# A change to a kernel

A Trainium2 kernel in raw Bass. Each change is traced through the code before it is run; then its result is given, and at the end why.

## The inputs

From the reference program:

~~~python
D_MODEL = 1024
BATCH = 1
SEQ = 256
DEPTH = 2
GRID_W = 64
CTX_LEN = 256
HEAD_DIM = 64
A_HEADS = 4
A_VDIM = 2 * HEAD_DIM
A_WIDTH = A_HEADS * A_VDIM
B_HEADS = 8
B_KV_HEADS = 2
B_REP = B_HEADS // B_KV_HEADS
B_WIDTH = B_HEADS * HEAD_DIM
A_Q_COLS = A_HEADS * 2 * HEAD_DIM
A_K_COLS = A_HEADS * 2 * HEAD_DIM
A_V_COLS = A_WIDTH
B_Q_COLS = B_HEADS * HEAD_DIM
B_K_COLS = B_KV_HEADS * HEAD_DIM
B_V_COLS = B_KV_HEADS * HEAD_DIM
IN_COLS = A_Q_COLS + A_K_COLS + A_V_COLS + B_Q_COLS + B_K_COLS + B_V_COLS
IN_SPLITS = (A_Q_COLS,
             A_Q_COLS + A_K_COLS,
             A_Q_COLS + A_K_COLS + A_V_COLS,
             A_Q_COLS + A_K_COLS + A_V_COLS + B_Q_COLS,
             A_Q_COLS + A_K_COLS + A_V_COLS + B_Q_COLS + B_K_COLS)
MIX_WIDTH = A_WIDTH + B_WIDTH
CONV_WIDTH = 3
MLP_HIDDEN = 4 * D_MODEL
ROPE_THETA = 10000.0
ROPE_FREQS = HEAD_DIM // 4
Q_BLOCK = 128
N_EVEN = (DEPTH + 1) // 2
N_ODD = DEPTH // 2
N_MOD = 6
EPS = 1e-6
DEPTH_2 = 1
def setup_inputs(seed=0):
    out = dict(first_inputs(seed))
    for name, value in second_inputs(seed + 1).items():
        if name != "x":
            out[name + "_2"] = value
    return out
def setup_inputs(seed=0):
    import zlib
    import numpy as np
    out = dict(_drawn_inputs(seed))
    spreads = {}
    factors = {'diff_lambda': 8.0,
     'diff_subln_g': 8.0,
     'q_norm_g': 8.0,
     'k_norm_g': 8.0,
     'conv_b': 8.0,
     'moba_q_gain_2': 5.832,
     'moba_k_gain_2': 4.59,
     'ffn_norm_g_2': 8.0,
     'peer_w_q_2': 3.982,
     'peer_sub_keys_2': 3.956,
     'peer_u_2': 4.364,
     'peer_v_2': 3.966}
    for name, (base, spread) in spreads.items():
        noise = np.random.default_rng([zlib.crc32(name.encode()), seed]).standard_normal(out[name].shape)
        drawn = base * np.exp(spread * noise) if base else spread * noise
        out[name] = __import__('jax').numpy.asarray(drawn.astype(out[name].dtype))
    for name, factor in factors.items():
        out[name] = (out[name] * factor).astype(out[name].dtype)
    return out
~~~

## The kernel

This version passes the check below. Parts that the changes do not touch are left out, as marked.

~~~python
from contextlib import ExitStack, contextmanager
import numpy as np
import concourse.bass as bass
from concourse import mybir
F32 = mybir.dt.float32
F32R = mybir.dt.float32r
U32 = mybir.dt.uint32
ALU = mybir.AluOpType
ACT = mybir.ActivationFunctionType
AX_X = mybir.AxisListType.X
P = 128
T = 256
D = 1024
KC = D // P
RING = 4
TRIP = 8
UNIT = 1024
# ... lines 18 to 46 left out
STAGES = [("ada0", EARLY_ADA), *FRONT, ("ada_late", LATE_ADA - MID_ADA), ("attn_out", 8), ("mlp0", 64),
          ("conv_in", 24), ("conv_out", 8), ("mlp1", 64), ("in2_qk", 16), ("in2_v", 12), ("in2_gates", 24),
          ("ret_out", 8), ("moba_out", 4), ("out2", 8), ("peer_q", 16), ("peer_keys", 2),
          ("peer_u", N_EXP), ("peer_v", N_EXP)]
FIRST_UNIT = {}
N_UNITS = 0
for _name, _n in STAGES:
    FIRST_UNIT[_name] = N_UNITS
    N_UNITS += _n
LATE_UNIT = [FIRST_UNIT[f"ada_mid{_n}"] + _k for _n in range(N_PROJ) for _k in range(len(late_after(_n)))]
LATE_UNIT += [FIRST_UNIT["ada_late"] + _k for _k in range(LATE_ADA - MID_ADA)]
PROJ_UNIT = [FIRST_UNIT[f"proj{_n}"] for _n in range(N_PROJ)]
SPLIT_STAGES = (*(f"ada_mid{_n}" for _n in range(N_PROJ)), "ada_late", "mlp0", "conv_in", "mlp1", "in2_qk", "in2_v", "in2_gates", "peer_q", "peer_u", "peer_v")
# ... lines 60 to 64 left out
for _name, _n in (("c", 16), ("ada_b0", 48), ("ada_b1", 48), ("ln_g", 32), ("ln_b", 32), ("mix_g", 8),
                  ("ffn_g", 8), ("conv_w", 24), ("conv_b", 8), ("subln_g", 1), ("qn_g", 1), ("kn_g", 1),
# ... lines 67 to 86 left out
    def add(self, k=1):
        self.n += k
        return self.now()
# ... lines 90 to 92 left out
def rolled(eng, trips, counts):
    was = {c: c.n for c, _ in counts}
    with eng.Fori(0, trips) as i:
        for c, per in counts:
            c.i, c.per = i, per
        yield i
        for c, per in counts:
            assert c.n - was[c] == per, (c.n, was[c], per)
    for c, per in counts:
        c.i, c.n = None, was[c] + per * trips
def build(nc, stream, x_t, ctx_t, params, consts, decay, lam_in, rel_bias, onehot, dist_mask, bias_rows, out):
    with ExitStack() as ctx:
# ... lines 105 to 113 left out
        ring = sb("ring", [P, RING, UNIT])
        ring_hi = sb("ring_hi", [P, RING, UNIT], F32R)
# ... lines 116 to 127 left out
        ring_lo = rounded("ring_lo", "ring", [P, RING, UNIT])
# ... lines 129 to 136 left out
        def param(name, k=0, n=1):
            a = PARAM[name] + k
            return par[:, a:a + n]
# ... lines 140 to 175 left out
        conv_z = area(0, 24, T)
        conv_u = area(6144, KC, T + 2)
        conv_y = area(8208, KC, T)
# ... lines 179 to 220 left out
        ps = ctx.enter_context(nc.psum_tensor("ps", [P, 8, 512], F32))
# ... lines 222 to 226 left out
        hi_ready = sem("hi_ready")
        lo_ready = [sem(f"lo_ready{s}") for s in range(RING)]
        units_begun = sem("units_begun")
        full = [sem(f"full{b}") for b in range(8)]
        emptied = [sem(f"emptied{b}") for b in range(8)]
# ... lines 232 to 255 left out
        mix_ready = sem("mix_ready")
# ... lines 257 to 278 left out
        mark = {}
        def at_trip(i, per, value):
            return value if i is None else i * per + value
        def unit_hi(act, u, i=None):
            s = u % RING
            act.wait_ge(landed[s], at_trip(i, 16 * TRIP // RING, 16 * (u // RING + 1)))
            act.activation(ring_hi[:, s, :], ring[:, s, :], ACT.Copy).then_inc(hi_ready, 1)
# ... lines 286 to 292 left out
        def _(pe):
# ... lines 294 to 357 left out
            def early_rows(g):
                b = EARLY_BANKS[g]
                start_fill(b)
                for k4 in range(4):
                    w = unit(FIRST_UNIT["ada0"] + 4 * g + k4)
# ... lines 363 to 594 left out
            pe.wait_ge(mix_ready, 1)
            def out_tiles(stage, src, mark_name, to_norm=False):
                for n in range(KC):
# ... lines 598 to 601 left out
                    k_tile(FIRST_UNIT[stage] + n, lambda kc: src[:, kc, :], 4 + n % 2)
                mark[mark_name] = (fills[4].n, fills[5].n)
# ... lines 604 to 634 left out
            def mlp(l):
                u0 = FIRST_UNIT[f"mlp{l}"]
                def up(j_static, u, i=None, first=False):
                    h_tile(u, h_hi_1, 4 + j_static % 2, i, first)
                def down(j_static, u, i=None, first=False, last=False):
                    w_hi, w_lo = split_unit(u, i)
                    j = j_static % 2
                    pe.wait_ge(hid_hi_ready, n_hid.add())
                    if first:
                        for b in range(4):
                            start_fill(b)
                    rows_in(u, i, w_hi, w_lo, hid_hi[:, j, :], hid_lo[:, j, :], hid_lo_ready, n_hid.now(), first, last)
                    if last:
                        for b in range(4):
                            fills[b].add()
                up(0, u0, first=True)
                up(1, u0 + 1)
                down(0, u0 + 2, first=True)
                with rolled(pe, 7, [(fills[4], 2), (fills[5], 2), (n_hid, 4)]) as i:
                    for j in range(1, 5):
                        up(j + 1, u0 + 1 + 2 * j, i)
                        down(j, u0 + 2 + 2 * j, i)
                for j in (29, 30):
                    up(j + 1, u0 + 1 + 2 * j)
                    down(j, u0 + 2 + 2 * j)
                down(31, u0 + 63, last=True)
            layer_norm(half_summed=True)
            wait_h()
            mlp(0)
            layer_norm()
            wait_h()
            with rolled(pe, 3, [(fills[4], 4), (fills[5], 4)]) as i:
                for n in range(8):
                    h_tile(FIRST_UNIT["conv_in"] + n, h_hi_1, 4 + n % 2, i, n == 0)
            mark["conv_gb"] = (fills[4].n, fills[5].n)
            pe.wait_ge(mix_ready, 2)
            out_tiles("conv_out", conv_y, "conv_out", to_norm=True)
            layer_norm(half_summed=True)
            wait_h()
            mlp(1)
# ... lines 675 to 680 left out
            with rolled(pe, 2, [(fills[4], 4), (fills[5], 4)]) as i:
                for n in range(8):
                    h_tile(FIRST_UNIT["in2_qk"] + n, h_hi_2, 4 + n % 2, i, n == 0)
            u = FIRST_UNIT["in2_v"]
# ... lines 685 to 690 left out
            def gate_tile(n, bank=None):
                h_tile(FIRST_UNIT["in2_gates"] + n, h_hi_2, 4 + n % 2 if bank is None else bank)
# ... lines 693 to 700 left out
            mark["gates"] = (fills[4].n, fills[5].n)
# ... lines 702 to 760 left out
            pe.wait_ge(mix_ready, 3)
            out_tiles("ret_out", ret, "ret_out")
            pe.wait_ge(mix_ready, 4)
            for n in range(4):
                w = unit(FIRST_UNIT["moba_out"] + n)
# ... lines 766 to 775 left out
            mark["moba_out"] = (fills[4].n, fills[5].n)
            pe.wait_ge(mix_ready, 5)
# ... lines 778 to 780 left out
            with rolled(pe, 2, [(fills[4], 4), (fills[5], 4)]) as i:
                for n in range(8):
                    h_tile(FIRST_UNIT["peer_q"] + n, h_hi_3, 4 + n % 2, i, n == 0)
            pe.wait_ge(emptied[4], fills[4].now())
            pe.wait_ge(emptied[5], fills[5].now())
            for un in range(2):
                w = unit(FIRST_UNIT["peer_keys"] + un)
# ... lines 788 to 799 left out
            def peer_u_tile(n, i=None):
                h_tile(FIRST_UNIT["peer_u"] + n, h_hi_3, 4 + n % 2, i)
            with rolled(pe, FIRST_GATED // 8, [(fills[4], 4), (fills[5], 4)]) as i:
# ... lines 803 to 815 left out
            mark["ungated"] = (fills[4].n, fills[5].n)
# ... lines 817 to 839 left out
            def expert_rows(e, i=None, last=False):
                u = FIRST_UNIT["peer_v"] + e
# ... lines 842 to 860 left out
            mark["experts"] = [fills[b].n + 1 for b in range(4)]
            for e in range(8):
                expert_rows(e)
            with rolled(pe, N_EXP // 8 - 2, []) as i:
# ... lines 865 to 869 left out
        def _(act):
            drains = {4: Count(), 5: Count()}
# ... lines 872 to 877 left out
            act.activation(cact[:, :, :], param("c", 0, 16).rearrange("p (k c) -> p k c", c=2),
# ... lines 879 to 883 left out
            def drain(b, dst, func=ACT.Copy, n=T, **kw):
                act.wait_ge(full[b], drains[b].add())
# ... lines 886 to 890 left out
            drains[4].add()
            drains[5].add()
# ... lines 893 to 910 left out
            for n in range(N_PROJ):
                for k in late_after(n):
                    unit_hi(act, LATE_UNIT[k])
                t = tile_done(n)
                if t is not None:
                    b = 4 + t % 2
                    drains[b].add()
                    if t <= 2:
                        act.wait_ge(full[b], drains[b].now())
# ... lines 920 to 923 left out
            for k in range(MID_ADA, MID_ADA + 4):
                unit_hi(act, LATE_UNIT[k])
            def ada_hi(q):
                if q < (LATE_ADA - MID_ADA) // 2:
                    for k in range(MID_ADA + 2 * q, MID_ADA + 2 * q + 2):
                        unit_hi(act, LATE_UNIT[k])
            n_nmax = Count()
            def attention(n_maps, exp_of, evac_of, between=None):
                for m in range(n_maps + 1):
                    if m < n_maps:
                        act.wait_ge(nmax_ready, n_nmax.add())
                        exp_of(m)
                    if m >= 1:
                        k = m - 1
                        b = 4 + k % 2
                        act.wait_ge(full[b], drains[b].add())
                        evac_of(k, b)
                    if between is not None:
                        between(m)
            def exp_a(m):
                for i in range(2):
                    c = 2 * (m % 2) + i
                    act.activation(ps[:, c, :], ps[:, c, :], ACT.Exp, bias=nmax[:, c:c + 1], scale=SCALE,
                                   accum_out=sums[:, c:c + 1]).then_inc(exp_ready, 1)
            def exp_b(m):
                c = m % 4
                act.activation(ps[:, c, :], ps[:, c, :], ACT.Exp, bias=nmax[:, c:c + 1], scale=SCALE,
                               accum_out=sums[:, c:c + 1]).then_inc(exp_ready, 1)
            def evac_ab(k, b):
                hd, qt = divmod(k, 2)
                act.activation(attn_t[:, hd % 2, :, qt * P:(qt + 1) * P],
                               ps[:, b, :].rearrange("p (a b) -> p a b", a=4), ACT.Copy).then_inc(emptied[b], 1)
            attention(8, exp_a, evac_ab, lambda m: ada_hi(m + 2))
            def between_b(m):
                ada_hi(m + 11)
                if m == 1:
                    act.wait_ge(o_ready, 1)
                    act.activation(sq[:, 0:4, :], o_a, ACT.Square).then_inc(squared, 1)
                if m == 5:
                    roots(8)
            attention(16, exp_b, evac_ab, between_b)
            for n in range(KC):
                drain(4 + n % 2, branch[:, n, :], ACT.Identity, scale=mod[0][:, G1 + n, 0:1])
            n_centred = Count()
            def square_halves(src, ready, count):
                for half in range(2):
                    c = slice(4 * half, 4 * half + 4)
                    act.wait_ge(ready, count.add())
                    act.activation(sq[:, c, :], src[:, c, :], ACT.Square).then_inc(squared, 1)
            def norm_square():
                square_halves(zc, centred, n_centred)
                roots(T)
            def half_h(scale, bias_, h_hi):
                act.wait_ge(normed, n_norm.add())
                for kc in range(4, KC):
                    kw = {} if bias_ is None else {"bias": bias_[:, kc:kc + 1]}
                    m = act.activation(h[:, kc, :], zc[:, kc, :], ACT.Identity, scale=scale[:, kc:kc + 1], **kw)
                m.then_inc(act_step, 1)
                act.wait_ge(act_step, n_act_step.add())
                act.activation(h_hi[:, 4:8, :], h[:, 4:8, :], ACT.Copy).then_inc(h_act, 1)
            def mlp(l):
                u0 = FIRST_UNIT[f"mlp{l}"]
                def hidden(j):
                    b = 4 + j % 2
                    act.wait_ge(full[b], drains[b].add())
                    act.activation(hid[:, j % 2, :], ps[:, b, 0:T], ACT.Relu).then_inc(emptied[b], 1)
                    act.wait_ge(emptied[b], drains[b].now())
                    act.activation(hid2[:, j % 2, :], hid[:, j % 2, :], ACT.Square).then_inc(hid_ready, 1)
                with rolled(act, HID_TILES // 4, [(drains[4], 2), (drains[5], 2)]) as i:
                    for j in range(4):
                        hidden(j)
                        unit_hi(act, u0 + 2 * j + 2, i)
                        unit_hi(act, u0 + 2 * j + 3, i)
            def first_hi(stage):
                for n in range(2):
                    unit_hi(act, FIRST_UNIT[stage] + n)
            def split_and_drain(stage, n, dst, func=ACT.Copy, i=None, ahead=True):
                if ahead:
                    unit_hi(act, FIRST_UNIT[stage] + n + 2, i)
                drain(4 + n % 2, dst, func)
            first_hi("mlp0")
            norm_square()
            half_h(gs, bs, h_hi_1)
# ... lines 1007 to 1017 stand in the diff
            norm_square()
            half_h(gs, bs, h_hi_1)
            mlp(1)
            norm_square()
            act.wait_ge(block1_done, 1)
            act.dma_start(dec, decay).then_inc(dec_in, 16)
            n_resid = Count()
            square_halves(resid, block1_done, n_resid)
            roots(T)
            half_h(param("mix_g", 0, 8), None, h_hi_2)
            with rolled(act, 2, [(drains[4], 4), (drains[5], 4)]) as i:
                for n in range(8):
                    split_and_drain("in2_qk", n, zz[:, i * 8 + n, :], i=i)
            act.wait_ge(emptied[5], drains[5].now())
            act.activation(sq, zz[:, 8:16, :], ACT.Square).then_inc(squared, 1)
            for n in range(2, 12):
                unit_hi(act, FIRST_UNIT["in2_v"] + n)
            first_hi("in2_gates")
            def gate_drain(n, func=ACT.Copy, bank=None):
                if n < 22:
                    unit_hi(act, FIRST_UNIT["in2_gates"] + n + 2)
                drain(4 + n % 2 if bank is None else bank, zz[:, 16 + n, :], func)
            roots(512, 2)
            gate_drain(0, ACT.Silu)
            roots(512)
            gate_drain(1, ACT.Silu)
            roots(512)
            for n in range(2, 8):
                gate_drain(n, ACT.Silu)
            gate_drain(8)
            act.wait_ge(centred, n_centred.add())
            act.activation(sq, zc, ACT.Square).then_inc(squared, 1)
            gate_drain(9)
            for f in range(4):
                roots(512)
                gate_drain(10 + f)
            gate_drain(14)
            gate_drain(15)
            def exp_m(m):
                hd, qt = divmod(m, 2)
                nk = P * (qt + 1)
                c, b = m % 2, m % 4
                act.activation(ps[:, b, 0:nk], ps[:, b, 0:nk], ACT.Exp, bias=nmax[:, c:c + 1],
                               accum_out=sums[:, c:c + 1]).then_inc(exp_ready, 1)
            def evac_m(k, b):
                hd, qt = divmod(k, 2)
                nt = qt + 1
                act.activation(m_attn_t[:, hd % 2, 0:nt, qt * P:(qt + 1) * P],
                               ps[:, b, 0:nt * P].rearrange("p (a b) -> p a b", a=nt), ACT.Copy).then_inc(emptied[b], 1)
            attention(16, exp_m, evac_m, lambda m: gate_drain(16 + m // 2, bank=4) if m % 2 == 0 and m < 16 else None)
            for n in range(KC):
                drain(4 + n % 2, y_a[:, n, :])
                if n in (1, 3):
                    c = slice(24 + 4 * (n - 1), 32 + 4 * (n - 1))
                    act.activation(zz[:, c, :], zz[:, c, :], ACT.Sigmoid).then_inc(gate_exp, 1)
            for n in range(KC):
                drain(4 + n % 2, y_b[:, n, :])
            for n in range(KC):
                drain(4 + n % 2, branch[:, n, :])
            first_hi("peer_q")
            square_halves(resid, block1_done, n_resid)
            roots(T)
            half_h(param("ffn_g", 0, 8), None, h_hi_3)
            with rolled(act, 1, [(drains[4], 4), (drains[5], 4)]) as i:
                for n in range(8):
                    split_and_drain("peer_q", n, qp[:, i * 8 + n, :], i=i)
            for n in range(8, 16):
                split_and_drain("peer_q", n, qp[:, n, :], ahead=n < 14)
            first_hi("peer_u")
            with rolled(act, FIRST_GATED // 8, [(drains[4], 4), (drains[5], 4)]) as i:
                for n in range(8):
                    split_and_drain("peer_u", n, act_e[:, i * 8 + n, :], ACT.Gelu, i=i)
            act.wait_ge(topk_done, 1)
            for tt in range(2):
                act.activation(found[tt][:, 2, :], found[tt][:, 2, :], ACT.Exp).then_inc(gate_exp, 1)
            for n in range(FIRST_GATED // 8 * 8, FIRST_GATED):
                split_and_drain("peer_u", n, act_e[:, n, :], ACT.Gelu)
            def expert_hi(e, i=None, row=None):
                if e >= 3:
                    unit_hi(act, FIRST_UNIT["peer_v"] + e, i)
                act.activation(e_hi[:, e % 4, :], act_e[:, e if row is None else row, :], ACT.Copy).then_inc(e_hi_ready, 1)
            for k in range(GATED_UNITS):
# ... lines 1100 to 1102 left out
                unit_hi(act, FIRST_UNIT["peer_u"] + n + 2)
                act.wait_ge(full[b], drains[b].add())
# ... lines 1105 to 1112 left out
            unit_hi(act, FIRST_UNIT["peer_v"] + 2)
# ... lines 1114 to 1116 left out
            with rolled(act, N_EXP // 8 - 1, []) as i:
                for e in range(8):
                    expert_hi(8 + e, i, i * 8 + 8 + e)
            for tt in range(2):
                act.wait_ge(full[2 * tt + 1], mark["experts"][2 * tt + 1])
# ... lines 1122 to 1126 left out
        def _(dve):
            steps = Count()
            reads = {b: Count() for b in (0, 1, 2, 3, 6, 7)}
            def step(ins):
                ins.then_inc(dve_step, 1)
                steps.add()
            def settle():
                dve.wait_ge(dve_step, steps.now())
# ... lines 1135 to 1144 left out
            step(dve.tensor_scalar(gsub, param("subln_g"), 1.0 - LAM_INIT, None, ALU.mult))
            step(dve.tensor_scalar(mqg, param("mq_g"), SCALE, None, ALU.mult))
# ... lines 1147 to 1161 left out
            def late_columns(row, with_heads=False):
# ... lines 1163 to 1168 left out
                step(dve.tensor_tensor(mod[l][:, at:at + 4, :], ps[:, 7, 0:8].rearrange("p (a b) -> p a b", b=2),
                                       param(f"ada_b{l}", at, 4).unsqueeze(2).broadcast_to([P, 4, 2]), ALU.add))
# ... lines 1171 to 1233 left out
            def rope_products(t):
# ... lines 1235 to 1243 left out
                if t <= 2:
                    g = param("qn_g") if t < 2 else param("kn_g")
# ... lines 1246 to 1383 left out
            dve.sem_inc(mix_ready, 1)
            late_row()
            late_columns(LATE_ADA // 4 - 1)
            def wait_branch(name):
                dve.wait_ge(emptied[4], mark[name][0])
                dve.wait_ge(emptied[5], mark[name][1])
            def fold(ln, md, sc, sh):
                g, b = param("ln_g", 8 * ln, 8), param("ln_b", 8 * ln, 8)
# ... lines 1392 to 1407 left out
                m.then_inc(h_own, 1)
                dve.wait_ge(h_own, n_h_own.add())
                dve.tensor_copy(h_hi[:, 0:4, :], h[:, 0:4, :]).then_inc(h_dve, 1)
                dve.wait_ge(h_dve, n_h_own.n + 2)
                dve.tensor_tensor(h_lo[:, 0:4, :], h[:, 0:4, :], h_hi[:, 0:4, :], ALU.subtract)
                dve.wait_ge(h_act, n_hact.add())
                dve.tensor_tensor(h_lo[:, 4:8, :], h[:, 4:8, :], h_hi[:, 4:8, :],
                                  ALU.subtract).then_inc(h_lo_ready, 1)
            def centre():
                filled(6)
                for c in (slice(0, 4), slice(4, 8)):
                    dve.tensor_tensor(zc[:, c, :], z[:, c, :], spread(ps[:, 6, 0:T], 4),
                                      ALU.subtract).then_inc(centred, 1)
            n_cent, n_hact, n_h_own = Count(), Count(), Count()
            n_hact.add(2)
            def layer_norm(to_h):
                centre()
                dve.wait_ge(centred, n_cent.add(2))
                dve.sem_inc(emptied[6], 1)
                normalise(variance(7, T), zc, to_h)
                if to_h:
                    half_h(gs, bs, h_hi_1)
                    for kc in range(KC):
                        step(dve.tensor_scalar(resid[:, kc, :], zc[:, kc, :], ga_[:, kc:kc + 1], ba_[:, kc:kc + 1],
                                               ALU.mult, ALU.add))
                    settle()
            def normalise(k, src, to_h=True):
                r = spread(inverse_root(k, T), 4)
                dve.tensor_tensor(zc[:, 4:8, :], src[:, 4:8, :], r, ALU.mult).then_inc(normed if to_h else dve_step, 1)
                if not to_h:
                    steps.add()
                step(dve.tensor_tensor(zc[:, 0:4, :], src[:, 0:4, :], r, ALU.mult))
                settle()
            def mixer_norm(l, name):
                fold(2 * l, l, SC2, SH2)
                for half in range(2):
                    for b in (4, 5):
                        dve.wait_ge(emptied[b], mark[name][b - 4] - 2 * (1 - half))
                    if half == 0:
                        settle()
                    c = slice(4 * half, 4 * half + 4)
                    dve.tensor_tensor(z[:, c, :], branch[:, c, :], resid[:, c, :], ALU.add).then_inc(summed, 1)
                layer_norm(True)
            def mlp_norm(l):
                if l == 0:
                    fold(1, 1, SC1, SH1)
                    settle()
                for n in range(KC):
                    b = n // 2
                    if n % 2 == 0:
                        filled(b)
                    m = dve.scalar_tensor_tensor(out=z[:, n, :], in0=ps[:, b, (n % 2) * T:(n % 2 + 1) * T],
                                                 scalar=mod[l][:, G2 + n, 0:1], in1=resid[:, n, :],
                                                 op0=ALU.mult, op1=ALU.add)
                    if n % 4 == 3:
                        m.then_inc(summed, 1)
                    elif n % 2 == 1:
                        m.then_inc(emptied[b], 1)
                dve.wait_ge(summed, 4 * l + 4)
                dve.sem_inc(emptied[1], 1)
                dve.sem_inc(emptied[3], 1)
                layer_norm(l == 0)
            n_hid = Count()
            def split_hidden(u0):
                def hidden(j):
                    dve.wait_ge(hid_ready, n_hid.add())
                    dve.tensor_copy(hid_hi[:, j % 2, :], hid2[:, j % 2, :]).then_inc(hid_hi_ready, 1)
                    dve.wait_ge(hid_hi_ready, n_hid.now())
                    dve.tensor_tensor(hid_lo[:, j % 2, :], hid2[:, j % 2, :], hid_hi[:, j % 2, :],
                                      ALU.subtract).then_inc(hid_lo_ready, 1)
                with rolled(dve, 7, [(n_hid, 4)]) as i:
                    for j in range(4):
                        hidden(j)
                        unit_lo(dve, u0 + 2 * j + 2, i)
                for j in range(28, 32):
                    hidden(j)
                    if j < 31:
                        unit_lo(dve, u0 + 2 * j + 2)
            mixer_norm(0, "attn_out")
            split_hidden(FIRST_UNIT["mlp0"])
# ... lines 1488 to 1509 stand in the diff
            for kc in range(KC):
                m = dve.tensor_scalar(resid[:, kc, :], zc[:, kc, :], param("ln_g", 24 + kc), param("ln_b", 24 + kc),
                                      ALU.mult, ALU.add)
                if kc % 4 == 3:
                    m.then_inc(block1_done, 1)
            n_b1 = Count()
            def rms_norm(g, h_hi):
                dve.wait_ge(block1_done, n_b1.add(2))
                normalise(variance(6, T), resid)
                half_h(param(g, 0, 8), None, h_hi)
            rms_norm("mix_g", h_hi_2)
            for v in range(3):
                for tt in range(2):
                    dst = rv[:, tt, 512 * v:512 * (v + 1)] if v < 2 else mv[:, tt, :]
                    filled(tt)
                    dve.tensor_copy(dst, ps[:, tt, :]).then_inc(emptied[tt], 1)
            flat_z = zz.rearrange("p a b -> p (a b)")
            def norm_mqk(f, inverse):
                dst = flat_z[:, 2048 + 512 * f:2048 + 512 * (f + 1)]
                step(dve.scalar_tensor_tensor(out=dst, in0=dst, scalar=mqg if f < 2 else param("mk_g"), in1=inverse,
                                              op0=ALU.mult, op1=ALU.mult))
            scaled_by_roots((6, 7, 6, 7), norm_mqk)
            for f in range(4):
                rope(6 + f % 2, zz[:, 2 * f:2 * f + 2, :], 2, "cos_1d", "sin_1d")
            dve.sem_inc(qk_ready, 1)
            dve.wait_ge(dec_in, 16)
            def ret_copy(hd):
                b = 6 + hd % 2
                filled(b)
                dve.tensor_copy(ret[:, hd, :], ps[:, b, 0:T]).then_inc(emptied[b], 1)
            for hd in range(8):
                b = hd % 4
                filled(b)
                dve.tensor_tensor(sdec[:, hd % 2, :], ps[:, b, 0:DEC], dec[:, hd, :], ALU.mult).then_inc(sdec_ready, 1)
                dve.wait_ge(sdec_ready, hd + 1)
                dve.sem_inc(emptied[b], 1)
                if hd >= 1:
                    ret_copy(hd - 1)
            ret_copy(7)
            dve.wait_ge(emptied[7], reads[7].n)
            dve.sem_inc(o_ready, 1)
            flat_r, flat_c = ret.rearrange("p a b -> p (a b)"), zc.rearrange("p a b -> p (a b)")
            for f in range(4):
                filled(6 + f % 2)
                c = slice(512 * f, 512 * (f + 1))
                dve.tensor_tensor(flat_c[:, c], flat_r[:, c], ps[:, 6 + f % 2, :], ALU.subtract).then_inc(
                    emptied[6 + f % 2], 1)
            dve.wait_ge(emptied[7], reads[7].n)
            dve.sem_inc(centred, 1)
            n_cent.add()
            wait_branch("gates")
            def norm_ret(f, inverse):
                c = slice(512 * f, 512 * (f + 1))
                step(dve.tensor_tensor(flat_c[:, c], flat_c[:, c], inverse, ALU.mult))
                settle()
                step(dve.tensor_tensor(flat_r[:, c], flat_c[:, c], flat_z[:, 4096 + 512 * f:4096 + 512 * (f + 1)],
                                       ALU.mult))
            scaled_by_roots((6, 7, 6, 7), norm_ret)
            settle()
            dve.sem_inc(mix_ready, 1)
            def max_m(m):
                hd, qt = divmod(m, 2)
                nk = P * (qt + 1)
                filled(m % 4)
                dve.tensor_reduce(nmax[:, m % 2:m % 2 + 1], ps[:, m % 4, 0:nk], AX_X, ALU.max,
                                  negate=True).then_inc(nmax_ready, 1)
            def norm_m(m):
                nk = P * (m % 2 + 1)
                c = m % 2
                dve.wait_ge(exp_ready, n_exp.add())
                step(dve.reciprocal(inv[:, c:c + 1], sums[:, c:c + 1]))
                settle()
                dve.tensor_scalar(m_attn[:, c, 0:nk], ps[:, m % 4, 0:nk], inv[:, c:c + 1], None,
                                  ALU.mult).then_inc(attn_ready, 1)
                dve.wait_ge(attn_ready, n_at.add())
                dve.sem_inc(emptied[m % 4], 1)
            def values_m(hd):
                if hd % 2 == 0:
                    return
                jt = hd // 2
# ... lines 1590 to 1594 left out
            dve.sem_inc(mix_ready, 1)
# ... lines 1596 to 1600 left out
            dve.tensor_tensor(merged, y_a, y_b, ALU.add).then_inc(mix_ready, 1)
            for half in range(2):
                for b in (4, 5):
                    dve.wait_ge(emptied[b], mark["out2"][b - 4] - 2 * (1 - half))
# ... lines 1605 to 1702 left out
            n_u[0].n, n_u[1].n = mark["ungated"]
# ... lines 1704 to 1715 left out
            def expert_lo(e, i=None, row=None):
# ... lines 1717 to 1719 left out
                if e % 2 == 0:
                    unit_lo(dve, FIRST_UNIT["peer_v"] + e, i)
# ... lines 1722 to 1731 left out
            with rolled(dve, N_EXP // 8 - 1, []) as i:
                for e in range(8):
                    expert_lo(8 + e, i, i * 8 + 8 + e)
            for tt in range(2):
                dve.wait_ge(full[2 * tt], mark["experts"][2 * tt])
                dve.tensor_copy(rows_out[:, tt, 0:512], ps[:, 2 * tt, :]).then_inc(dve_rows, 1)
        @block.gpsimd
        def _(pool):
            def units_lo(stage, trips, which=range(TRIP)):
                with pool.Fori(0, trips) as i:
                    for n in which:
                        unit_lo(pool, FIRST_UNIT[stage] + n, i)
# ... lines 1744 to 1747 left out
            unit_lo(pool, FIRST_UNIT["mlp0"])
            units_lo("mlp0", 8, odd)
            units_lo("conv_in", 3)
            unit_lo(pool, FIRST_UNIT["mlp1"])
            units_lo("mlp1", 8, odd)
            units_lo("in2_qk", 6)
            for n in range(20, 24):
                unit_lo(pool, FIRST_UNIT["in2_gates"] + n)
# ... lines 1756 to 1766 left out
                    sp.wait_ge(units_begun, r * RING + (s + 2 - RING))
                    load(r * RING + s, s)
            for v in range(N_UNITS // RING * RING, N_UNITS):
                sp.wait_ge(units_begun, v + 2 - RING)
                load(v, v % RING)
            for tt in range(2):
                sp.wait_ge(dve_rows, tt + 1)
                sp.dma_start(out[tt, :, 0:512], rows_out[:, tt, 0:512]).then_inc(stored, 16)
def _constants():
    c = np.zeros((P, N_CONST), np.float32)
    def put(name, a):
        c[:, CONST[name]:CONST[name] + a.shape[1]] = a
    put("ident", np.eye(P))
    put("mean_d", np.full((P, P), 1.0 / D))
    put("mean_64", np.kron(np.eye(2), np.full((HEAD, HEAD), 1.0 / HEAD)))
    put("mean_128", np.full((P, P), 1.0 / P))
    f = np.arange(HEAD)
    def rotation(half):
        r = np.zeros((HEAD, HEAD))
        first = f % (2 * half) < half
        r[f[first], f[first] + half] = -1.0
        r[f[~first], f[~first] - half] = 1.0
        return np.kron(np.eye(2), r).T
    put("rot_2d", rotation(HEAD // 4))
    put("rot_1d", rotation(HEAD // 2))
    put("pair", np.concatenate([np.tile(np.eye(2), (2, 1)), np.zeros((P - 4, 2))]))
    put("flip", np.eye(P)[::-1])
    put("iota", np.tile(np.arange(P), (P, 1)))
    put("iota16", np.tile(np.arange(TOPK), (P, 1)))
    t = np.arange(T)
    nf = HEAD // 4
    inv_freq = np.float32(10000.0) ** (-np.arange(nf, dtype=np.float32) / nf)
    where = np.stack([t // 64, t % 64]).astype(np.float32)
    ang = (where[f // 32] * inv_freq[f % nf][:, None]).astype(np.float32)
    put("cos_2d", np.tile(np.cos(ang), (2, 1)))
    put("sin_2d", np.tile(np.sin(ang), (2, 1)))
    half = HEAD // 2
    inv = np.float32(10000.0) ** (-np.arange(half, dtype=np.float32) / half)
    ang = (t[None].astype(np.float32) * inv[f % half][:, None]).astype(np.float32)
    put("cos_1d", np.tile(np.cos(ang), (2, 1)))
    put("sin_1d", np.tile(np.sin(ang), (2, 1)))
    return c
def _decay():
    log_g = np.log1p(-np.exp2(-5.0 - np.arange(8)))
    rel = np.arange(T)[None, :] - np.arange(P)[:, None]
    d = np.where(rel[:, None, :] >= 0, np.exp(np.maximum(rel, 0)[:, None, :] * log_g[None, :, None]), 0.0) * SCALE
    return np.concatenate([d, d[:, :, 0:P]], axis=2).astype(np.float32)
def _distances():
    import math
    dist = 255 - np.arange(DIST)
    n = np.maximum(dist, 0)
    nf = np.maximum(n, 1).astype(np.float32)
    large = 16 + (np.log(nf / np.float32(16)) / np.float32(math.log(2048 / 16)) * np.float32(16)).astype(np.int32)
    bucket = np.where(n < 16, n, np.minimum(large, 31))
    onehot = (np.arange(32)[:, None] == bucket[None]).astype(np.float32)
    mask = np.where(dist < 0, np.float32(MASKED), np.float32(0.0))
    return onehot, np.tile(mask, (8, 1)).astype(np.float32)
def _units(a):
    def tiles(w):
        return w.reshape(KC, P, -1, P).transpose(2, 1, 0, 3).reshape(-1, P, UNIT)
    def wide(w):
        return w.reshape(4, 2, P, -1, 512).transpose(3, 0, 2, 1, 4).reshape(-1, P, UNIT)
    def mlp(w1, w2):
        up, down = tiles(w1), w2.reshape(HID_TILES, P, UNIT)
        body = np.stack([up[1:], down[:-1]], axis=1).reshape(-1, P, UNIT)
        return [up[:1], body, down[-1:]]
    w = a["attn_w_in"][0]
    aq, ak, v, bq, bk, bvw = np.split(w, [512, 1024, 1536, 2048, 2176], axis=1)
    bq = bq.reshape(D, 2, 4, HEAD).transpose(0, 2, 1, 3).reshape(D, 512)
    wo = a["attn_w_out"][0]
    wo_b = wo[512:].reshape(2, 4, HEAD, D).transpose(1, 0, 2, 3).reshape(512, D)
    w2 = a["w_in_2"][0]
    rq, rk, rvw, rg, mq, mk, mvw, ga, gb = np.split(w2, np.cumsum([512, 512, 1024, 1024, 512, 512, 512, 1024]), axis=1)
    gate_b, gate_c, xv = np.split(a["conv_w_in"][0], 3, axis=1)
    keys = a["peer_sub_keys_2"][0].reshape(16, N_EXP, P)
    u = a["peer_u_2"][0].reshape(N_EXP, N_EXP, KC, P)
    proj = np.concatenate([tiles(bq), tiles(bk), tiles(aq), tiles(ak), wide(v), tiles(bvw)])
    ada = np.concatenate([wide(a["ada_w"][0]), wide(a["ada_w"][1])])
    late = ada[EARLY_ADA:]
    front = [part for n in range(N_PROJ) for part in (proj[n:n + 1], late[late_after(n).start:late_after(n).stop])]
# ... lines 1847 to 1853 stand in the diff
        tiles(a["w_out_2"][0]), tiles(a["peer_w_q_2"][0]),
        keys.transpose(2, 0, 1).reshape(P, 2, UNIT).transpose(1, 0, 2),
        u.transpose(1, 3, 2, 0).reshape(N_EXP, P, UNIT),
        a["peer_v_2"][0].reshape(N_EXP, N_EXP, UNIT).transpose(1, 0, 2),
    ]
def _params(a):
    def cols(v):
        return np.ascontiguousarray(v).reshape(-1, P).T
    twice = lambda v: np.tile(v.reshape(-1), 2).reshape(P, 1)
    c = np.stack([a["c"][0], a["c_ctx"]], axis=-1).reshape(KC, P, 2).transpose(1, 0, 2).reshape(P, 16)
    parts = [c, cols(a["ada_b"][0]), cols(a["ada_b"][1]), cols(a["ln_g"]), cols(a["ln_b"]), cols(a["mix_norm_g_2"]),
             cols(a["ffn_norm_g_2"]), cols(a["conv_w"]), cols(a["conv_b"]), a["diff_subln_g"].reshape(P, 1),
             twice(a["q_norm_g"]), twice(a["k_norm_g"]), twice(a["moba_q_gain_2"]), twice(a["moba_k_gain_2"])]
    return np.ascontiguousarray(np.concatenate(parts, axis=1))
def kernel(**inputs):
    import concourse.bacc as bacc
    from concourse.bass_utils import run_bass_kernel_spmd
    a = {k: np.asarray(v) for k, v in inputs.items()}
    parts = _units(a)
    stream = np.empty((N_UNITS, P, UNIT), np.float32)
    at = 0
    for p in parts:
        stream[at:at + len(p)] = p
        at += len(p)
    assert at == N_UNITS
    def features(v):
        return np.ascontiguousarray(v.reshape(T, KC, P).transpose(2, 1, 0))
    onehot, dist_mask = _distances()
    arrays = {
        "stream": stream, "x_t": features(a["x"]), "ctx_t": features(a["ctx"]), "params": _params(a),
        "consts": _constants(), "decay": _decay(),
        "lam_in": np.ascontiguousarray(np.broadcast_to(a["diff_lambda"], (P, 4, HEAD))),
        "rel_bias": np.ascontiguousarray(a["rel_bias_2"]), "onehot": onehot, "dist_mask": dist_mask,
    }
    nc = bacc.Bacc("TRN2", target_bir_lowering=False, num_devices=1)
    args = [nc.dram_tensor(n, v.shape, F32, kind="ExternalInput").ap() for n, v in arrays.items()]
    bias_rows = nc.dram_tensor("bias_rows", (8, DIST), F32).ap()
    out = nc.dram_tensor("out", (2, P, D), F32, kind="ExternalOutput").ap()
    build(nc, *args, bias_rows, out)
    r = run_bass_kernel_spmd(nc, [arrays], core_ids=[0])
    y = r.results[0]["out"]
    return np.ascontiguousarray(y).reshape(1, T, D)
~~~

## The check

Each version is built for the chip and then run in the instruction-level simulator with its race detector on. The run must end, and the outputs must be finite and agree with the reference within bounds. A version can fail by a data race, a semaphore race, a deadlock, NaN or inf, wrong values, a read of memory that it has not written, or a refusal by the build. The simulator fills memory that was never written with NaN and refuses most reads of bytes that still belong to an earlier tile. The race detector takes semaphore waits and drains, with what follows from them, as order. Queue order serves between TensorE's matmuls and transposes, except in the row-tile case below; on another engine it does not order a compute instruction's write after an earlier compute instruction's read, whatever the distance. It also counts as data races, when nothing orders them, two engines on one PSUM bank and 32-partition quadrant, reads included; two matmuls from different row tiles of one tiling mode into one bank and quadrant; and two Pool instructions in which different Q7 cores both read or both write the same 16 partitions, the cores being counted from each operand's start partition. A wait on an engine's compute instruction covers its earlier compute instructions. Most reads of SBUF or PSUM bytes last written under another tensor's name are refused, padding included.

## Change 1, to the kernel above

~~~diff
--- before.py
+++ after.py
@@ -1007,11 +1007,12 @@
             mlp(0)
             norm_square()
             half_h(gs, bs, h_hi_1)
-            with rolled(act, 2, [(drains[4], 4), (drains[5], 4)]) as i:
-                for n in range(8):
-                    split_and_drain("conv_in", n, conv_z[:, i * 8 + n, :], i=i)
-            for n in range(16, 24):
-                split_and_drain("conv_in", n, conv_z[:, n, :], ahead=n < 22)
+            for n in range(24):
+                if n % 3 != 1:
+                    split_and_drain("conv_in", n, conv_z[:, n % 3 * 8 + n // 3, :], ahead=n < 22)
+                else:
+                    unit_hi(act, FIRST_UNIT["conv_in"] + n + 2)
+                    drains[4 + n % 2].add()
             for n in range(KC):
                 drain(4 + n % 2, branch[:, n, :], ACT.Identity, scale=mod[1][:, G1 + n, 0:1])
             first_hi("mlp1")
@@ -1488,22 +1489,30 @@
             mlp_norm(0)
             step(dve.memset(conv_u[:, :, 0:1], 0.0))
             step(dve.memset(conv_u[:, :, T + 1:T + 2], 0.0))
-            dve.wait_ge(emptied[4], mark["conv_gb"][0] - 4)
-            dve.wait_ge(emptied[5], mark["conv_gb"][1] - 4)
-            step(dve.tensor_tensor(conv_u[:, :, 1:T + 1], conv_z[:, 0:8, :], conv_z[:, 8:16, :], ALU.mult))
             settle()
+            def conv_bank(n):
+                return 4 + n % 2, mark["conv_gb"][n % 2] - 12 + n // 2 + 1
             for kc in range(KC):
-                step(dve.tensor_scalar(conv_y[:, kc, :], conv_u[:, kc, 0:T], param("conv_w", kc), param("conv_b", kc),
+                b, fill = conv_bank(3 * kc)
+                dve.wait_ge(emptied[b], fill)
+                b, fill = conv_bank(3 * kc + 1)
+                dve.wait_ge(full[b], fill)
+                dve.tensor_tensor(conv_u[:, kc, 1:T + 1], ps[:, b, 0:T], conv_z[:, kc, :],
+                                  ALU.mult).then_inc(emptied[b], 1)
+                dve.wait_ge(emptied[b], fill)
+                y_ps = ps[:, kc % 2, 0:T]
+                step(dve.tensor_scalar(y_ps, conv_u[:, kc, 0:T], param("conv_w", kc), param("conv_b", kc),
                                        ALU.mult, ALU.add))
-            for tap in (1, 2):
-                settle()
-                for kc in range(KC):
-                    step(dve.scalar_tensor_tensor(out=conv_y[:, kc, :], in0=conv_u[:, kc, tap:tap + T],
-                                                  scalar=param("conv_w", 8 * tap + kc), in1=conv_y[:, kc, :],
+                for tap in (1, 2):
+                    settle()
+                    step(dve.scalar_tensor_tensor(out=y_ps, in0=conv_u[:, kc, tap:tap + T],
+                                                  scalar=param("conv_w", 8 * tap + kc), in1=y_ps,
                                                   op0=ALU.mult, op1=ALU.add))
-            settle()
-            wait_branch("conv_gb")
-            dve.tensor_tensor(conv_y, conv_y, conv_z[:, 16:24, :], ALU.mult).then_inc(mix_ready, 1)
+                settle()
+                b, fill = conv_bank(3 * kc + 2)
+                dve.wait_ge(emptied[b], fill)
+                m = dve.tensor_tensor(conv_y[:, kc, :], y_ps, conv_z[:, 16 + kc, :], ALU.mult)
+            m.then_inc(mix_ready, 1)
             mixer_norm(1, "conv_out")
             split_hidden(FIRST_UNIT["mlp1"])
             mlp_norm(1)
@@ -1847,7 +1856,7 @@
     return [
         ada[:EARLY_ADA], *front, late[MID_ADA:],
         tiles(np.concatenate([wo[:512], wo_b])), *mlp(a["mlp_w1"][0], a["mlp_w2"][0]),
-        tiles(gate_c), tiles(xv), tiles(gate_b), tiles(a["conv_w_out"][0]), *mlp(a["mlp_w1"][1], a["mlp_w2"][1]),
+        np.stack([tiles(gate_c), tiles(xv), tiles(gate_b)], axis=1).reshape(-1, P, UNIT), tiles(a["conv_w_out"][0]), *mlp(a["mlp_w1"][1], a["mlp_w2"][1]),
         tiles(rq), tiles(rk), tiles(mq), tiles(mk), wide(rvw), wide(mvw), tiles(rg), tiles(ga), tiles(gb),
         tiles(a["ret_w_branch_2"][0]),
         a["moba_w_branch_2"][0].reshape(4, P, 4, 2 * P).transpose(2, 1, 0, 3).reshape(-1, P, UNIT),
~~~

### Trace

1. The diff, hunk by hunk.
- ACT, conv_in: the rolled 16 tiles and the static tail become one loop `for n in range(24)`. Tiles with `n % 3 != 1` still go through `split_and_drain` into `conv_z`. The others only run `unit_hi(act, FIRST_UNIT["conv_in"] + n + 2)` and count a drain. It touches `hi_ready`, `ring_hi`, `landed`, banks 4 and 5, and `emptied[4]`, `emptied[5]`.
- DVE, conv: one loop per chunk reads the middle tile from PSUM bank 4 or 5, forms `conv_u`, accumulates taps in `y_ps` (bank 0 or 1), and writes `conv_y`. It touches `full`, `emptied`, `dve_step`, `mix_ready`.
- Host: the three conv weights are interleaved as c, x, b per chunk.

2. Host order. `np.stack([...], axis=1).reshape(-1, P, UNIT)` gives unit 3k = gate_c tile k, 3k+1 = xv tile k, 3k+2 = gate_b tile k. ACT writes `conv_z[:, n % 3 * 8 + n // 3, :]`: n=0 to row 0, n=2 to row 16, n=12 to row 4, n=23 to row 16+7=23. DVE reads rows `kc` and `16 + kc`. The layout agrees with the old product gate_c*xv, then times gate_b. Rows 8 to 15 are no longer written, and no printed conv line reads them any more.

3. Fill numbers. PE runs 3 trips of 8 tiles, so each bank gains 12 fills, and `mark["conv_gb"]` is base+12. `conv_bank(n)` gives base + n//2 + 1: n=0 is base4+1, n=1 is base5+1, n=13 is base5+7, n=22 is base4+12. These match the tile's place in its bank. ACT's `drains[4 + n % 2].add()` keeps its count level over the skipped tiles.

4. Can `emptied[b]` be met by two engines' increments? Bank 4's skipped tiles are 4, 10, 16, 22; bank 5's are 1, 7, 13, 19. Each tile has one drainer. The next tile in that bank begins with a start_fill whose body is left out; in the passing code the fills are numbered against `emptied`, so increments of one bank come one at a time. DVE's `dve.wait_ge(emptied[b], fill)` after its own product can be met only by that product, which orders `conv_u` before the taps.

5. Tap chain. `tensor_scalar` into `y_ps`, then settle, tap 1, settle, tap 2, settle, product. Every read-after-write has a wait. Operands: the taps have one SBUF tensor and one PSUM tensor, fp32 out; the PSUM page allows one PSUM tensor input for VectorE and 4-byte writes. The first product also has one PSUM input, `ps[:, b, 0:T]`. Legal.

6. Is bank 0 or 1 free when DVE writes it? `mlp_norm(0)` read it last; `dve.wait_ge(summed, 4 * l + 4)` covers those reads, since the last increment sits on n=7. PE's mlp(1) fills come after `mix_ready` 2. Chunk kc+2 rewrites the bank that chunk kc's unincremented product read; chunk kc+1's waits on later DVE instructions cover that read. No conflict shows here.

7. The halo memsets are followed by `settle()`. The last product carries `mix_ready`, and a wait on it covers the earlier `conv_y` rows. That hunk closes.

8. Return to ACT: how many `unit_hi` calls does the new loop make, and for which units? `first_hi("conv_in")`, in left-out context or nearby, would cover units 0 and 1; the loop covers n+2. The stage has 24 units, so the last legal n is 21. The old tail stated that with `ahead=n < 22`. In the new loop n=23 has 23 % 3 = 2 and `ahead=False`. But n=22 has 22 % 3 = 1, so it takes the `else` branch, which has no guard. It runs `unit_hi(act, FIRST_UNIT["conv_in"] + 24)`, which is `conv_out` unit 0.

9. Is that call harmless? `SPLIT_STAGES` lists conv_in and mlp1 but not "conv_out"; `conv_out` goes through `out_tiles`. `unit_hi` waits `landed[s]`, writes `ring_hi[:, s, :]`, and does `.then_inc(hi_ready, 1)`. So `hi_ready` gains an increment that no split unit owns.

10. Does it hang? Loading unit 24 asks `units_begun` of u-2, so conv_in tile 21 must have begun. That needs bank 5's tile 19 emptied by DVE, which needs only tile 18 drained by ACT, already issued. ACT can proceed. The ring read also ends before the slot is reloaded: PE's conv_out follows `mix_ready` 2, which follows `emptied` of tile 23, a later ACT instruction. No deadlock and no race on unit 24 itself.

11. What follows the surplus? Let H be the rightful count of `hi_ready` after conv_in; the real value is H+1. The bodies of `unit_lo` and `split_unit` are left out; their waits must be on `hi_ready`, the only semaphore ACT raises when `ring_hi` is written. GpSimd's next work is `unit_lo(pool, FIRST_UNIT["mlp1"])`. It would wait for H+1, and that is met by the surplus, before ACT's `first_hi("mlp1")` is even issued. If the count is per split unit, as `SPLIT_STAGES` suggests, GpSimd subtracts with slot s of mlp1 unit 0, conv_in+32, the same slot as conv_in+24. That slot holds conv_out unit 0 or a DMA load in flight, while the DMA into `ring` and ACT's copy into `ring_hi` are still to come.

12. Could another order save it? ACT reaches `first_hi("mlp1")` only after draining the eight conv_out tiles, long after n=22. Nothing printed makes GpSimd wait for that. Every later wait on `hi_ready` is likewise one early: mlp1, in2_qk, in2_v, gates, peer units. For units 0 and 1 of mlp1 PE itself waits for h, which ACT makes after `first_hi`, but the low part has no such cover.

13. Weighing. The DVE rewrite, the marks and the layout hold. The unguarded `unit_hi` at n=22 shifts `hi_ready` by one, and the first consumer is GpSimd's mlp1 split, reading ring bytes unordered with their writers. Wrong values would follow too, but the race detector should meet the unordered accesses first. All increments of `hi_ready` come from ACT in order, so a semaphore race is less likely. Forecast: a data race.

Verdict before the run: it fails with a data race (chance of passing: 5 in 100).

### Result

The version failed with a data race.

~~~text
RaceCondition: Single-core race (core 0)
READ(ring) without proper synchronization with prior op WRITE(ring_lo_49) which is Pool instruction #130, but this READ is only synchronized with Pool instructions through #129.
Prior Instruction I-13573 :  PL TensorTensor wait:S[hi_ready]>=169 out=[dt.float32r@ring_lo_49_set+2048:[[4096, 128], [1, 1024]]] in=[dt.float32@ring_set+2048:[[4096, 128], [1, 1024]], dt.float32r@ring_hi_set+2048:[[4096, 128], [1, 1024]]] op=AluOpType.subtract  update:S[lo_ready2]++1
Current Instruction I-2209 :  PE Matmult wait:S[emptied4]>=50 out=[dt.float32@ps_set+2048:[[4096, 128], [1, 256]]] in=[dt.float32@arena_set+8208:[[32768, 128], [1, 256]], dt.float32@ring_set+2048:[[4096, 128], [1, 128]]] start_tensor_calc=True stop_tensor_calc=False tile_size=(128, 128) tile_position=(0, 0)  update:S[units_begun]++1
~~~

## Trying a fix

Step 8 found it: at n=22 the unguarded `unit_hi` adds a `hi_ready` increment. The Pool subtract waiting for `hi_ready` 169 likely is step 11's mlp1 split; it touches slot 2 (`ring_set+2048`) unordered with PE's conv_out Matmult (`arena_set+8208`), waiting `emptied4` 50.

~~~diff
--- before.py
+++ after.py
@@ -1012,5 +1012,6 @@
                     split_and_drain("conv_in", n, conv_z[:, n % 3 * 8 + n // 3, :], ahead=n < 22)
                 else:
-                    unit_hi(act, FIRST_UNIT["conv_in"] + n + 2)
+                    if n < 22:
+                        unit_hi(act, FIRST_UNIT["conv_in"] + n + 2)
                     drains[4 + n % 2].add()
             for n in range(KC):
~~~

The guard leaves conv_in with 24 `hi_ready` increments, two likely from `first_hi` and 22 from n=0 to 21, so the mlp1 split waits for ACT's own copy again. The drain count at n=22 stays, the increment taken away is one that no split unit owns, and no wait is added, so no deadlock arises. The failing matmul already reads `conv_y`, so the conv exchange had largely run. A wrong value or later race hidden behind the first remains a small risk. Chance of passing: 93 in 100.

The patched version passed the check.

The run confirms that the guard on `unit_hi` removes the race; the patched version was not run on a chip. It cures the fault and gives up no overlap and no part of the change. The fix section's "two likely from `first_hi`" is false: it guessed at left-out lines, and the printed last trip of `mlp(0)` splits u0+64 and u0+65, which are conv_in units 0 and 1. No later race was hidden.

## Why change 1 failed

The rule comes from the code: a shared count such as `hi_ready` identifies a unit only while each increment belongs to a unit that its consumer expects. Before the change, `ahead=n < 22` kept that bound.

What the surplus damages follows from `ring_lo = rounded("ring_lo", "ring", [P, RING, UNIT])`: the low parts lie over `ring` itself, so a split released too early overwrites the slot's weights. The body of `rounded` is left out, but the message pairs a write of `ring_lo_49` with a read of `ring` in the same slot.

A chip would be harmed: the Trainium skill's "Trainium Architecture — The Big Picture" says that engines synchronize only through semaphores. Weights of conv_out would probably be replaced by residuals, and mlp1 unit 0 left without its own low part (not run).

The trace in hindsight. Steps 8 and 11 decided it: the unguarded call at n=22, then Pool's mlp1 wait met one early in conv_out's slot.

Step 8, "`first_hi("conv_in")`, in left-out context or nearby, would cover units 0 and 1", is false. In `mlp(0)` the last trip reaches u0+64 and u0+65, which are those two units.

Step 10, "no race on unit 24 itself", is false: that unit is conv_out unit 0, and the reported pair is Pool's write over its slot against PE's read of it. The step weighed only the reload of the slot.

Step 13, "reading ring bytes unordered with their writers", names another pair than the reported one, in which Pool's write through `ring_lo` meets PE's read of `ring`.

Step 11 rested on the left-out `unit_lo`; the message shows that the Pool split does wait on `hi_ready`. That the awaited number counts one increment per split unit is not in a printed line; it is inferred, and the pass with the guard agrees with it. The patched version keeps the DVE rewrite and the host order, and passes with them.

To carry over. When a rolled loop with a guarded tail is merged into one loop with two branches, check that every branch keeps the bound on look-ahead work, and count what a surplus semaphore increment releases on the next engine, including buffers that overlay another.
